# A change to a kernel

A Trainium2 kernel in raw Bass. Each change is traced through the code before it is run; then its result is given, and at the end why.

## The inputs

From the reference program:

~~~python
D_MODEL = 1024
BATCH = 1
SEQ = 256
DEPTH = 1
MEM_LEN = 256
HEAD_DIM = 64
LRU_WIDTH = D_MODEL // 2
LRU_BLOCKS = 8
LRU_BLOCK_W = LRU_WIDTH // LRU_BLOCKS
CONV_W = 4
LRU_C = 8.0
MOBA_HEADS = 4
MOBA_WIDTH = MOBA_HEADS * HEAD_DIM
MOBA_BLOCK = 256
MOBA_TOPK = 3
Q_CHUNK = 128
MEM_HEADS = 4
MEM_WIDTH = MEM_HEADS * HEAD_DIM
MIX_WIDTH = LRU_WIDTH + MOBA_WIDTH + MEM_WIDTH
IN_WIDTH = 2 * LRU_WIDTH + 3 * MOBA_WIDTH + MEM_WIDTH
D_FF = ((8 * D_MODEL // 3 + 127) // 128) * 128
NORM_EPS = 1e-6
DEPTH_2 = 2
CHUNK = 64
Q_BLOCK = 128
EPS = 1e-6
MAX_OFFSET = 4096
HG_HEADS = 4
HG_DK = 128
HG_DV = 128
HG_WIDTH = HG_HEADS * HG_DV
MLA_HEADS = 8
MLA_NOPE = 64
MLA_ROPE = 32
MLA_V = 64
MLA_Q_LORA = 384
MLA_KV_LORA = 256
MLA_DQK = MLA_NOPE + MLA_ROPE
MLA_WIDTH = MLA_HEADS * MLA_V
ROPE_BASE = 10000.0
N_EXPERTS = 16
N_GROUPS = 4
EXPERTS_PER_GROUP = N_EXPERTS // N_GROUPS
TOPK_GROUPS = 1
TOP_K = 2
D_EXPERT = 512
IN_COLS = int(sum(IN_SIZES))
_drawn_inputs = setup_inputs
def setup_inputs(seed=0):
    out = dict(first_inputs(seed))
    for name, value in second_inputs(seed + 1).items():
        if name != "x":
            out[name + "_2"] = value
    return out
def setup_inputs(seed=0):
    import zlib
    import numpy as np
    out = dict(_drawn_inputs(seed))
    spreads = {}
    factors = {'ffn1_norm': 3.167,
     'mix_norm': 4.784,
     'mem_norm': 8.0,
     'lru_a_b': 27.211,
     'lru_x_b': 21.348,
     'moba_q_norm': 6.528,
     'moba_k_norm': 4.124,
     'mem_q_norm': 5.165,
     'mem_k_norm': 8.0,
     'ffn2_norm': 3.191,
     'norm1_g_2': 4.068,
     'hg_lb_logits_2': 4.631,
     'hg_norm_g_2': 29.069,
     'q_norm_g_2': 21.704,
     'kv_norm_g_2': 19.268,
     'final_g_2': 8.724,
     'lru_conv_b': 3.359,
     'norm2_g_2': 8.0,
     'router_bias_2': 8.0}
    for name, (base, spread) in spreads.items():
        noise = np.random.default_rng([zlib.crc32(name.encode()), seed]).standard_normal(out[name].shape)
        drawn = base * np.exp(spread * noise) if base else spread * noise
        out[name] = __import__('jax').numpy.asarray(drawn.astype(out[name].dtype))
    for name, factor in factors.items():
        out[name] = (out[name] * factor).astype(out[name].dtype)
    return out
~~~

## The kernel

This version passes the check below. Parts that the changes do not touch are left out, as marked.

~~~python
from contextlib import ExitStack
import numpy as np
import concourse.bass as bass
from concourse import mybir
F32 = mybir.dt.float32
F32R = mybir.dt.float32r
I32 = mybir.dt.int32
U8 = mybir.dt.uint8
ALU = mybir.AluOpType
ACT = mybir.ActivationFunctionType
AX = mybir.AxisListType
P = 128
SEQ = 256
T = SEQ // P
D = 1024
KC = D // P
# ... lines 17 to 23 left out
HGH, DK = 4, 128
QL, KVL, ROPE, NOPE, MV = 384, 256, 32, 64, 64
MH = 8
DQK = NOPE + ROPE
NE, NG, EPG, DE = 16, 4, 4, 512
CHUNK = 64
FB = 256
RING = 6
TILE = 2048
# ... lines 33 to 36 left out
ADA = 6 * D
ADA_LOOP, ADA_EDGE = 1280, 512
ADA_OPS = 6 * KC
ARENA = 27200
PICKS = T * SEQ + P
# ... lines 42 to 50 stand in the diff
def ffn_pos(n, kind, c):
    if kind == "down":
        return 3 * n - 1 if c == n - 1 else 3 * c + 4
    off = {"gate": 0, "up": 1}[kind]
    return off if c == 0 else 3 * c - 1 + off
def build(nc, a):
    ctx = ExitStack()
    with ctx:
# ... lines 59 to 62 left out
        bank = [ctx.enter_context(nc.psum_tensor(f"bank{i}", [P, 512], F32)) for i in range(8)]
# ... lines 64 to 68 left out
        ring = sb("ring", [P, RING, TILE])
# ... lines 70 to 92 left out
        ranks = sb("ranks", [P, 3, NE])
# ... lines 94 to 96 left out
        fits = sb("fits", [P, 8], I32)
        by_slot = sb("by_slot", [P, 8])
        w_slot = by_slot[:, 0:1]
# ... lines 100 to 104 left out
        def view(at, *shape):
            n = int(np.prod(shape))
            assert at + n <= ARENA, (at, shape)
            v = arena[:, at:at + n]
            if len(shape) == 2:
                v = v.rearrange("p (a b) -> p a b", b=shape[1])
            if len(shape) == 3:
                v = v.rearrange("p (a b c) -> p a b c", b=shape[1], c=shape[2])
            if len(shape) == 4:
                v = v.rearrange("p (a b c d) -> p a b c d", b=shape[1], c=shape[2], d=shape[3])
            return v
# ... lines 116 to 185 left out
        tail_hi = rounded("tail_hi", 4096, 2, TILE)
# ... lines 187 to 191 left out
        h_full = tuple(z[:, :, :].rearrange("p a b -> p (a b)").rearrange("p (k s) -> p k s", k=4) for z in (small_a, small_b))
# ... lines 193 to 195 left out
        cb = view(0, NE, SEQ)
        sel = view(4096, NE, P)
        ep = view(6144, HGH * SEQ)
        combT = view(7168, SEQ)[0:NE, :]
# ... lines 200 to 205 stand in the diff
        own_off = view(7441, 1)
        own_rank = view(7442, 1)
        above = view(7456, NE)
        turned_order = view(7472, NE)
        order_i = view(7488, 2, NE).bitcast(I32)
        comb = view(7520, T, NE)
        combT_sparse = view(7552, SEQ)[0:NE, :]
        moe_hi = rounded("moe_hi", 10240, 3, TILE)
        xw_parts = (rounded("xw_hi", 25120, KC, P), rounded("xw_lo", 26144, KC, P))
# ... lines 215 to 220 left out
        posT = rounded("posT", 18432, SEQ)
        pos_bc = view(18688, NE, SEQ)
        pick = rounded("pick", 22784, T, PICKS)
        rt = dist[:, :, :].rearrange("p t (a b) -> p (t a) b", b=T * NE)
        slot_no = view(24064, T * NE)
        before = view(24096, P)
        slot_row = view(24224, PICKS)
        pick_own = view(24224, T, P)
        off_f = view(24880, 2, NE)
        own = view(24912, T * NE)
        own2 = view(24944, 3, T)
        fin = level_mask[:, :, :].rearrange("p a b -> p (a b)")
        sel_r = over("sel_r", hT_at, NE, P)
        hid, hidT_hi, hidT_lo = small_a[:, 1, :], hid_hi[:, 0, :], hid_hi[:, 1, :]
# ... lines 235 to 240 stand in the diff
        rows, row_loads = {}, []
        def param(tile, name, ap, n):
            at = sum(v[2] for v in rows.values() if v[0] == tile)
            rows[name] = (tile, at, n)
            row_loads.append((tile, at, n, ap))
# ... lines 246 to 270 left out
        def col(name, i=0, n=1):
            tile, at, _ = rows[name]
            return pcol[:, tile, at + i:at + i + n]
        stream, place, total = [], {}, 0
# ... lines 275 to 334 left out
        ring_full = [sem(f"ring_full{i}") for i in range(RING)]
        tiles_used = sem("tiles_used")
        ada_full = [sem(f"ada_full{n}") for n in range(2)]
        block = ctx.enter_context(nc.Block())
        def slot_view(pos, kind):
            w = ring[:, pos % RING, :]
            if kind == 3 * QL:
                return w[:, 0:3 * QL].rearrange("p (k n) -> p k n", k=3)
            if kind in (512, 1024):
                return w.rearrange("p (k n) -> p k n", n=kind)
# ... lines 345 to 354 stand in the diff
                return FIRST.index(kind)
            if e == 1 and kind in FIRST[0:4]:
                return 6 + FIRST.index(kind)
            if kind in ("d0", "d1"):
                return 6 * NE - 2 + ("d0", "d1").index(kind) if e == NE - 1 else 10 + 6 * (e - 1) + ORDER.index(kind)
            return 10 + 6 * (e - 2) + ORDER.index(kind)
        def wide_tile(kind, e):
            return 6 * WIDE.index(e) + FIRST.index(kind)
# ... lines 363 to 382 left out
        def _(sp):
            sp.dma_start(x[:, :, :], a["x"][0].rearrange("(t p) d -> p t d", p=P)).then_inc(s["x_in"], 16)
            sp.wait_ge(s["zeroed"], 1)
            for tile_, at, n, ap in row_loads[1::3]:
                sp.dma_start(prow[at:at + n, tile_, :], ap).then_inc(s["rows_in_hw"], 16)
# ... lines 388 to 391 left out
            def load(pos, src, i=0, step=RING):
                if not (isinstance(i, int) and pos < RING):
                    sp.wait_ge(tiles_used, step * i + (pos - RING + 1))
                n, k = src.shape[2], src.shape[1]
                dst = ring[:, pos % RING, 0:n * k].rearrange("p (k n) -> p k n", k=k)
                sp.dma_start(dst, src).then_inc(ring_full[pos % RING], 16)
            for entry in stream:
# ... lines 399 to 402 left out
                if len(entry) == 4:
# ... lines 404 to 417 left out
                        load(pos + tile_of("g0", p), half(gate, e, 0), i, STEP)
                        load(pos + tile_of("g1", p), half(gate, e, 1), i, STEP)
                        load(pos + tile_of("u1", p), half(up, e, 1), i, STEP)
                    def down_up(p, e, e_before, i=0):
                        load(pos + tile_of("u0", p), half(up, e, 0), i, STEP)
                        load(pos + tile_of("d0", p - 1), down_half(e_before, 0), i, STEP)
                        load(pos + tile_of("d1", p - 1), down_half(e_before, 1), i, STEP)
# ... lines 425 to 428 left out
                    with sp.Fori(0, (NE - 4) // TURN) as i:
                        before_, wide = expert_at(1, i), expert_at(2, i)
# ... lines 431 to 482 left out
        def _(pool):
            done = [0]
            def link(ins):
                done[0] += 1
                ins.then_inc(s["pool_chain"], 1)
                pool.wait_ge(s["pool_chain"], done[0])
            pool.wait_ge(s["zeroed"], 1)
            for tile_, at, n, ap in row_loads[2::3]:
                pool.dma_start(prow[at:at + n, tile_, :], ap).then_inc(s["rows_in"], 16)
# ... lines 492 to 494 left out
            pool.affine_select(out=ident[:, :], in_=ident[:, :], compare_op=ALU.not_equal, fill=1.0,
                               base=0, pattern=[[-1, P]], channel_multiplier=1).then_inc(s["ident"], 1)
# ... lines 497 to 502 left out
            for t in range(T):
                ins = pool.affine_select(out=dist[:, t, :], in_=dist[:, t, :], compare_op=ALU.is_ge, fill=-NEG,
                                         base=t * P, pattern=[[-1, SEQ]], channel_multiplier=1)
# ... lines 506 to 523 left out
            pool.wait_ge(s["silu"], 2)
            row = dict(channel_multiplier=0, allow_small_or_imprecise_dtypes=True)
            pool.iota(ranks[:, 0, :], [[-1, NE]], base=NE, **row)
            pool.iota(ranks[:, 1, :], [[1, NE]], base=0, **row)
            link(pool.memset(ranks[:, 2, 0:1], float(NE - 1)))
            for column, n in ((half_col, HALF), (quarter_col, QUART)):
# ... lines 530 to 539 stand in the diff
            upper = []
            for n, L in enumerate(LEVELS[:-1]):
                upper.append(level_mask[:, n, :].rearrange("p (m two c) -> p m two c", two=2, c=L)[:, :, 1, :])
                ins = pool.memset(upper[n], 1.0)
            link(ins)
            for n, L in enumerate(LEVELS[:-1]):
                ins = pool.affine_select(out=upper[n], in_=upper[n], compare_op=ALU.is_ge, fill=0.0,
                                         base=0, pattern=[[-2 * L, P // (2 * L)], [0, L]], channel_multiplier=1)
            link(ins)
            for n, L in enumerate(LEVELS[:-1]):
                pool.affine_select(out=upper[n], in_=upper[n], compare_op=ALU.is_ge, fill=0.0,
                                   base=L - 1, pattern=[[2 * L, P // (2 * L)], [0, L]], channel_multiplier=-1)
            link(pool.memset(level_mask[:, 7, :], 0.0))
            pool.affine_select(out=level_mask[:, 7, :], in_=level_mask[:, 7, :], compare_op=ALU.not_equal, fill=1.0,
                               base=0, pattern=[[-1, P]], channel_multiplier=1).then_inc(s["patterns"], 1)
# ... lines 555 to 568 left out
        def _(act):
            A = act.activation
            def used(name):
                pos = place[name[0]] + name[1] if isinstance(name, tuple) else place[name]
                act.wait_ge(tiles_used, pos + 1)
# ... lines 574 to 576 left out
            def norm(run, event, count, split=None, rows_first=False):
                squares[0] += 1
                act.wait_ge(s[event], count)
# ... lines 580 to 598 left out
            def every_token(l):
                pos0 = place[f"moe.{l}"]
                def step(e, i=0):
                    act.wait_ge(tiles_used, RING * i + (pos0 + tile_of("g1", e) + 1))
# ... lines 603 to 629 left out
            def split(name, after=None, halves=(0, 1)):
                pos, j = place[name], split_no[name]
                act.wait_ge(ring_full[pos % RING], 16 * (pos // RING + 1))
                used(after or split_tiles[j - 2])
                for half in halves:
                    c = slice(half * TILE // 2, (half + 1) * TILE // 2)
                    A(mix_hi(name)[:, c], ring[:, pos % RING, c], ACT.Copy).then_inc(s["mix_hi"], 1)
            def ffn_begin(name, halves=(0, 1)):
                pos = place[name]
                act.wait_ge(ring_full[pos % RING], 16 * (pos // RING + 1))
                for half in halves:
                    c = slice(half * TILE // 2, (half + 1) * TILE // 2)
                    A(w_hi[:, 0, c], ring[:, pos % RING, c], ACT.Copy).then_inc(s["w_hi"], 1)
            def ffn(name, n, base, between=None):
                pos0 = place[name]
                def split(i, q):
                    act.wait_ge(ring_full[(pos0 + q) % RING], 16 * i + 16 * ((pos0 + q) // RING + 1))
                    if q >= 2:
                        act.wait_ge(tiles_used, RING * i + (pos0 + q - 1))
                    for half in range(2):
                        c = slice(half * TILE // 2, (half + 1) * TILE // 2)
                        A(w_hi[:, q % 2, c], ring[:, (pos0 + q) % RING, c], ACT.Copy).then_inc(s["w_hi"], 1)
                def silu(i, c):
                    p = c % 2
                    act.wait_ge(tiles_used, RING * i + (pos0 + ffn_pos(n, "gate", c) + 1))
                    if base + c >= 2:
                        act.wait_ge(s["hidden"], 2 * i + (base + c - 1))
                    A(small_a[:, p, :], bank[4 + 2 * p][:, :], ACT.Silu).then_inc(s["silu"], 1)
                def hidden(i, c):
                    act.wait_ge(s["product"], 2 * i + (base + c + 1))
# ... lines 660 to 679 left out
            def sparse(l):
                pos0 = place[f"moe.{l}"]
                def consumed(kind, e, i=0):
                    act.wait_ge(tiles_used, STEP * i + (pos0 + tile_of(kind, e) + 1))
# ... lines 684 to 691 stand in the diff
                def expert_input(k):
# ... lines 693 to 702 stand in the diff
                    if e in WIDE:
                        A(pick_own, pick[:, :, bass.ds(off, P)].bitcast(F32), ACT.Copy).then_inc(s["pick_own"], 1)
                        A(xw_parts[0][:, :, :], xg[:, :, bass.ds(off, P)], ACT.Copy)
                        A(xw_wide, xg[:, :, bass.ds(off, P)], ACT.Copy).then_inc(s["wide_in"], 1)
                    else:
                        n = slots_of(e)
# ... lines 709 to 715 stand in the diff
                    if e:
                        act.wait_ge(s["m_prod"], TURN * i + (NE * l + e))
                    A(small_a[:, 0, 0:n], bank[4][:, 0:n], ACT.Silu).then_inc(s["m_silu"], 1)
                def hid_high(e, i=0):
                    act.wait_ge(s["m_hidT"], TURN * i + (NE * l + e + 1))
                    if e in WIDE:
                        A(hidT_hi, bank[4][:, :], ACT.Copy).then_inc(s["m_hid_hi"], 1)
                    else:
                        A(hidT_quarter if e in QUARTER else hidT_half, bank[4][:, 0:4 * slots_of(e)], ACT.Copy).then_inc(s["m_hid_hi"], 1)
                def ye_high(e, i=0):
                    consumed("d1", e, i)
                    if e:
                        act.wait_ge(s["scattered"], TURN * i + (NE * l + e))
                    if e in WIDE:
                        for half in range(2):
                            ins = A(ye_parts[:, 0, half * 512:(half + 1) * 512], bank[6 + half][:, :], ACT.Copy)
                    elif e in QUARTER:
                        ins = A(ye_quarter, bank[6][:, 0:SEQ], ACT.Copy)
                    else:
                        ins = A(ye_half, bank[6][:, :], ACT.Copy)
                    ins.then_inc(s["ye_hi"], 1)
                def pos_copies(b):
                    for n in range(4):
                        act.wait_ge(s["pos_bc"], 8 * l + 4 * b + n + 1)
                        A(pos_bc[:, 8 * b + 2 * n:8 * b + 2 * n + 2, :], two[n], ACT.Copy).then_inc(s["pos_out"], 1)
                def wide(e, i=0):
                    hi("g0", e, i)
                    ye_high(e - 1, i)
                    hi("g1", e, i)
                    hi("u1", e, i)
                    window(e + 1, i)
# ... lines 747 to 793 stand in the diff
                for r in rows_:
                    ins = A(dst[:, r, :], src(r), ACT.Exp, bias=stat[:, 4, r:r + 1], scale=scale,
                            accum_out=stat[:, 5, r:r + 1])
                return ins
            def gain(name, off=0):
                return lambda k: col(name, off + k)
            act.wait_ge(s["zeroed"], 1)
            for tile_, at, n, ap in row_loads[0::3]:
                act.dma_start(prow[at:at + n, tile_, :], ap).then_inc(s["rows_in_hw"], 16)
# ... lines 803 to 890 left out
            for l in range(LAYERS):
# ... lines 892 to 1007 left out
                        ins.then_inc(s["mT_act"], 1)
                split(f"w_out3.{l}", after=f"br_a1.{l}")
                norm(next(roots), "x", 7 + 4 * l, rows_first=True)
                turn(6 + 2 * l, hT, lambda k: modp[:, 1, k:k + 1], lambda k: modp[:, 0, k:k + 1])
# ... lines 1012 to 1023 stand in the diff
                    sparse(l)
                with act.Else():
                    every_token(l)
                    if l < LAYERS - 1:
# ... lines 1028 to 1031 left out
        def _(pe):
            mm, tr = pe.matmul, pe.transpose
            def landed(pos, i=0):
                pe.wait_ge(ring_full[pos % RING], 16 * i + 16 * (pos // RING + 1))
# ... lines 1036 to 1049 left out
            def by_feature(name, out, x_lo, turned=None):
# ... lines 1051 to 1062 left out
                ins.then_inc(tiles_used, 1)
            def by_token(name, out, x_lo):
# ... lines 1065 to 1071 left out
                ins.then_inc(tiles_used, 1)
            def rows_parts(name, l_parts, out, start, stop, half_done=None):
# ... lines 1074 to 1084 left out
                ins.then_inc(tiles_used, 1)
            def mem_product(name, out):
# ... lines 1087 to 1095 left out
                ins.then_inc(tiles_used, 1)
# ... lines 1097 to 1108 left out
            def every_token(l):
                pos0 = place[f"moe.{l}"]
                def rows(kind, e, out, kh, i=0):
                    at = pos0 + tile_of(kind, e)
# ... lines 1113 to 1140 left out
            def ffn(name, n, base, turned):
                pos0 = place[name]
                h_parts = (hT_hi, hT_lo)
                hid_parts = (hid_hi, hid_lo)
                def parts(i, q, kind):
                    pe.wait_ge(s["w_lo"], RING * i + (3 * base + q + 1))
                    return ring_tile(w_hi, q, kind), ring_tile(w_lo, pos0 + q, kind)
                def first(i, c, early=False):
                    p = c % 2
                    if base + c >= 2:
                        pe.wait_ge(s["hidden"], 2 * i + (base + c - 1))
                    for b, kind in enumerate(("gate", "up")):
# ... lines 1153 to 1163 left out
                        ins.then_inc(tiles_used, 1)
                def second(i, c, start=False, stop=False):
                    pe.wait_ge(s["hidden"], 2 * i + (base + c + 1))
# ... lines 1167 to 1176 left out
                    ins.then_inc(tiles_used, 1)
# ... lines 1178 to 1192 left out
            def sparse(l):
                pos0 = place[f"moe.{l}"]
                W6 = 6 * len(WIDE)
                def gather():
# ... lines 1197 to 1199 left out
                    for k in range(KC):
                        for n, (hl, t) in enumerate(((0, 0), (0, 1), (1, 0), (1, 1))):
                            ins = mm(IN_BANK[k][:, :], xn_parts[hl][:, t, k * P:(k + 1) * P], pick[:, t, 0:2 * SEQ],
                                     start=n == 0, stop=n == 3)
                        ins.then_inc(s["gathered"], 1)
                def parts(kind, e, n, i):
                    j = wide_tile(kind, e)
                    pe.wait_ge(s["moe_lo"], 6 * i + (W6 * l + j + 1))
                    return ring_tile(moe_hi, j, n), ring_tile(w_lo, pos0 + tile_of(kind, e), n)
                def whole(kind, e, n, i):
                    at = pos0 + tile_of(kind, e)
                    pe.wait_ge(ring_full[at % RING], 16 * TURN * i + 16 * (at // RING + 1))
# ... lines 1212 to 1232 stand in the diff
                            ins = mm(out[:, :], xw_parts[xp][:, 4 * kh + k, 0:P], w[wp][:, k, :],
                                     start=kh == 0 and k == 0 and m == 0, stop=kh == 1 and k == 3 and m == 2)
                    ins.then_inc(tiles_used, 1)
                def weights(e, i=0):
                    if e:
                        pe.wait_ge(s["pick_own"], TURN * i + ((NE - 1) * l + e))
                        if e - 1 in WIDE:
                            pe.wait_ge(s["m_hid_lo"], i + (len(WIDE) * l + WIDE.index(e - 1) + 1))
                        else:
# ... lines 1242 to 1251 stand in the diff
                    if e not in WIDE:
                        if e in QUARTER:
                            for kh, kind in enumerate(("d0", "d1")):
                                w = whole(kind, e, 1024, i)
                                for kk in range(2):
                                    for c in range(4):
                                        ins = mm(bank[6][c * QUART:(c + 1) * QUART, 0:SEQ],
                                                 hidT_quarter[:, (2 * kh + kk) * QUART:(2 * kh + kk + 1) * QUART],
                                                 w[:, kk, c * SEQ:(c + 1) * SEQ], start=kh == 0 and kk == 0, stop=kh == 1 and kk == 1)
                                ins.then_inc(tiles_used, 1)
                            return
                        h = hidT_half.rearrange("p (j s) -> p j s", j=2)
                        for kh, kind in enumerate(("d0", "d1")):
# ... lines 1265 to 1269 left out
                            ins.then_inc(tiles_used, 1)
                        return
                    pe.wait_ge(s["m_hid_lo"], i + (len(WIDE) * l + WIDE.index(e) + 1))
                    h = [z.rearrange("p (k s) -> p k s", k=4) for z in (hidT_hi, hidT_lo)]
                    for kh, kind in enumerate(("d0", "d1")):
# ... lines 1275 to 1280 left out
                        ins.then_inc(tiles_used, 1)
                def scatter(e, i=0, first=False, last=False):
                    pe.wait_ge(s["put"], TURN * i + (NE * l + e + 1))
                    pe.wait_ge(s["ye_hi"], TURN * i + (NE * l + e + 1))
                    if e in WIDE:
                        pe.wait_ge(s["ye_lo"], i + (len(WIDE) * l + WIDE.index(e) + 1))
                    if e in QUARTER:
                        for n in range(2):
# ... lines 1289 to 1295 left out
                            if n == 0:
                                ins.then_inc(s["put_round"], 1)
                                pe.wait_ge(s["put_round"], i + (len(QUARTER) * l + QUARTER.index(e) + 1))
# ... lines 1299 to 1313 left out
                def turn_hidden(e, i=0):
                    pe.wait_ge(s["m_prod"], TURN * i + (NE * l + e + 1))
# ... lines 1316 to 1318 left out
                def spread(b):
                    for n in range(4):
                        if b:
                            pe.wait_ge(s["pos_out"], 8 * l + n + 1)
# ... lines 1323 to 1326 left out
                def gate_up(e, i=0):
                    pe.wait_ge(s["w_slot"], TURN * i + (NE * l + e + 1))
# ... lines 1329 to 1496 left out
            for l in range(LAYERS):
# ... lines 1498 to 1543 left out
                def mla_scores(part):
                    for h in (range(MH), range(4), range(4, MH))[part]:
                        t, keys = (1, SEQ) if part else (0, P)
                        at = (h % 4 if part else h) * keys
# ... lines 1548 to 1620 left out
                for h in range(MH):
                    o, at = (h % 2) * MV, (h // 2 % 2) * SEQ
# ... lines 1623 to 1705 left out
        def _(v):
            done = [0]
            def link(ins):
                done[0] += 1
                ins.then_inc(s["dve_chain"], 1)
                v.wait_ge(s["dve_chain"], done[0])
            ts, tt, stt, cp = v.tensor_scalar, v.tensor_tensor, v.scalar_tensor_tensor, v.tensor_copy
# ... lines 1713 to 1763 left out
            def every_token(l):
                pos0 = place[f"moe.{l}"]
                def step(e, i=0):
                    v.wait_ge(s[f"full_act.{l}"], i + (e + 2))
                    v.wait_ge(tiles_used, RING * i + (pos0 + tile_of("u1", e) + 1))
# ... lines 1769 to 1804 left out
            def ffn_begin(name, base):
                slot = place[name] % RING
                for half in range(2):
                    v.wait_ge(s["w_hi"], 6 * base + half + 1)
# ... lines 1809 to 1811 left out
            def ffn(name, n, base, between=()):
                pos0 = place[name]
                def split(i, q):
                    for half in range(2):
                        v.wait_ge(s["w_hi"], 2 * RING * i + (2 * (3 * base + q) + half + 1))
# ... lines 1817 to 1820 left out
                def product(i, c):
                    p = c % 2
                    v.wait_ge(s["silu"], 2 * i + (base + c + 1))
                    v.wait_ge(tiles_used, RING * i + (pos0 + ffn_pos(n, "up", c) + 1))
                    tt(small_a[:, p, :], small_a[:, p, :], bank[5 + 2 * p][:, :], M).then_inc(s["product"], 1)
                def hidden(i, c):
                    p = c % 2
                    v.wait_ge(s["hid_hi"], 2 * i + (base + c + 1))
                    tt(hid_lo[:, p, :], small_a[:, p, :], hid_hi[:, p, :].bitcast(F32), ALU.subtract).then_inc(s["hidden"], 1)
# ... lines 1830 to 1873 left out
            def sparse(l):
                pos0 = place[f"moe.{l}"]
                def lo(kind, e, i=0):
                    slot, j = (pos0 + tile_of(kind, e)) % RING, wide_tile(kind, e)
                    for half in range(2):
                        v.wait_ge(s["moe_hi"], 12 * i + (12 * len(WIDE) * l + 2 * j + half + 1))
                        c = slice(half * TILE // 2, (half + 1) * TILE // 2)
                        ins = tt(w_lo[:, slot, c], ring[:, slot, c], moe_hi[:, j % 3, c].bitcast(F32), ALU.subtract)
                    ins.then_inc(s["moe_lo"], 1)
                def expert_input(k):
# ... lines 1884 to 1896 stand in the diff
                    cp(w_slot, bank[4][:, 0:1]).then_inc(s["w_slot"], 1)
                def product(e, i=0):
                    n = 4 * slots_of(e)
                    v.wait_ge(s["w_slot"], TURN * i + (NE * l + e + 1))
                    v.wait_ge(s["m_silu"], TURN * i + (NE * l + e + 1))
                    v.wait_ge(tiles_used, STEP * i + (pos0 + tile_of("u1", e) + 1))
                    stt(hid[:, 0:n], small_a[:, 0, 0:n], w_slot, bank[5][:, 0:n], M, M).then_inc(s["m_prod"], 1)
                def hid_low(e, i=0):
                    v.wait_ge(s["m_hid_hi"], TURN * i + (NE * l + e + 1))
                    tt(hidT_lo, bank[4][:, :], hidT_hi.bitcast(F32), ALU.subtract).then_inc(s["m_hid_lo"], 1)
                def puts(e, i=0):
                    if e:
                        v.wait_ge(s["scattered"], TURN * i + (NE * l + e))
                    else:
                        v.wait_ge(s["pos_out"], 8 * l + 8)
                    out, slots = (put[:, :], slot_col) if e in WIDE else (put_narrow, quarter_col if e in QUARTER else half_col)
                    ts(out, pos_bc[:, bass.ds(TURN * i + e, 1), :], slots, None, ALU.is_equal).then_inc(s["put"], 1)
                def ye_low(e, i=0):
                    v.wait_ge(s["ye_hi"], TURN * i + (NE * l + e + 1))
                    for half in range(2):
                        c = slice(half * 512, (half + 1) * 512)
                        ins = tt(ye_parts[:, 1, c], bank[6 + half][:, :], ye_parts[:, 0, c].bitcast(F32), ALU.subtract)
                    ins.then_inc(s["ye_lo"], 1)
                def wide(e, i=0):
                    weights(e, i)
                    puts(e - 1, i)
                    lo("g0", e, i)
                    lo("g1", e, i)
                    lo("u1", e, i)
# ... lines 1926 to 1955 stand in the diff
                cp(posT[0:NE, :], bank[0][0:NE, 0:SEQ]).then_inc(s["posT"], 1)
                cp(combT_sparse, bank[0][0:NE, SEQ:2 * SEQ]).then_inc(s["posT"], 1)
# ... lines 1958 to 1978 stand in the diff
                halves[0] += 1
                for t in range(T):
                    if t:
                        whole_done()
                    else:
                        v.wait_ge(s["acc_half"], halves[0])
                    for half in range(2):
                        xs = x[:, t, half * 512:(half + 1) * 512]
                        ins = stt(xs, out[2 * t + half][:, :], scale, xs, M, AD)
# ... lines 1988 to 2003 left out
            def modulation(l):
# ... lines 2005 to 2009 left out
                stt(modc[:, l, 32:40], modc[:, l, 32:40], 1.0, col("n2", 8 * l, 8), AD, M).then_inc(s["mod"], 1)
# ... lines 2011 to 2200 left out
            for l in range(LAYERS):
# ... lines 2202 to 2275 left out
                def span(n, L):
# ... lines 2277 to 2285 left out
                    else:
# ... lines 2287 to 2289 left out
                        wide = lambda z: z.broadcast_to([P, HGH, CHUNK])
# ... lines 2291 to 2387 left out
                tt(oaT_parts[1][:, :, :], oaT[:, :, :], oaT_parts[0][:, :, :].bitcast(F32), ALU.subtract).then_inc(s["oaT_lo"], 1)
# ... lines 2389 to 2458 left out
                link(stt(r(12), r(10), 2 * NEG, r(9), M, AD))
# ... lines 2460 to 2464 left out
                link(v.reciprocal(mx, mx))
                tt(r(15), r(13), mx.unsqueeze(2).broadcast_to([P, T, NE]), M).then_inc(s["combine"], 1)
                v.wait_ge(s["counts"], run)
                rows3 = lambda z: z.rearrange("p (t e) -> p t e", t=T)
                count = bank[1][:, 2 * NE:3 * NE]
# ... lines 2470 to 2483 stand in the diff
                v.tensor_reduce(own2[:, 0, :], rows3(own), AX.X, ALU.max)
                link(v.tensor_reduce(own2[:, 1, :], rows3(own), AX.X, AD))
                link(tt(own2[:, 2, :], own2[:, 1, :], own2[:, 0, :], ALU.subtract))
                for t in range(T):
                    ins = ts(pick[:, t, :], slot_row, own2[:, 0, t:t + 1], None, ALU.is_equal)
                link(ins)
                for t in range(T):
                    ins = stt(pick[:, t, :], slot_row, own2[:, 2, t:t + 1], pick[:, t, :].bitcast(F32), ALU.is_equal, AD)
# ... lines 2492 to 2497 left out
                ts(turned_order, ranks[:, 2, :], own_rank, None, ALU.is_equal).then_inc(s["routed"], 1)
# ... lines 2499 to 2501 left out
                v.wait_ge(s["fits"], run)
# ... lines 2503 to 2545 left out
~~~

## The check

Each version is built for the chip and then run in the instruction-level simulator with its race detector on. The run must end, and the outputs must be finite and agree with the reference within bounds. A version can fail by a data race, a semaphore race, a deadlock, NaN or inf, wrong values, a read of memory that it has not written, or a refusal by the build. The simulator fills memory that was never written with NaN and refuses most reads of bytes that still belong to an earlier tile. The race detector takes semaphore waits and drains, with what follows from them, as order. Queue order serves between TensorE's matmuls and transposes, except in the row-tile case below; on another engine it does not order a compute instruction's write after an earlier compute instruction's read, whatever the distance. It also counts as data races, when nothing orders them, two engines on one PSUM bank and 32-partition quadrant, reads included; two matmuls from different row tiles of one tiling mode into one bank and quadrant; and two Pool instructions in which different Q7 cores both read or both write the same 16 partitions, the cores being counted from each operand's start partition. A wait on an engine's compute instruction covers its earlier compute instructions. Most reads of SBUF or PSUM bytes last written under another tensor's name are refused, padding included.

## Change 1, to the kernel above

~~~diff
--- before.py
+++ after.py
@@ -42,9 +42,9 @@
 ORDER = ("u0", "d0", "d1", "g0", "g1", "u1")
 FIRST = ("u0", "g0", "g1", "u1", "d0", "d1")
 HALF, QUART = P // 2, P // 4
-WIDE = (0, 2, 5, 8, 11, 14)
-NARROW = tuple(p for p in range(NE) if p not in WIDE)
-QUARTER = (3, 6, 9, 12, 15)
+WIDE = (3, 6, 9, 12)
+NARROW = tuple(p for p in range(1, NE) if p not in WIDE)
+QUARTER = (2, 5, 8, 11, 14, 15)
 N_HALF = len(NARROW) - len(QUARTER)
 TURN = 3
 STEP = 6 * TURN
@@ -200,6 +200,7 @@
         xg = view(0, KC, PICKS)
         xw_quarter = view(5120, KC, QUART)
         xw_half = view(5632, KC, HALF)
+        xw_last = view(5632, KC, QUART)
         xw_wide = view(6144, KC, P)
         key = view(7424, NE)
         own_key = view(7440, 1)
@@ -235,6 +236,10 @@
         hidT_half, hidT_quarter = small_b[:, 0, 0:SEQ], small_b[:, 0, 0:P]
         def slots_of(e):
             return P if e in WIDE else QUART if e in QUARTER else HALF
+        def input_of(e):
+            if e == 0:
+                return xg[:, :, 0:HALF]
+            return xw_half if e not in QUARTER else xw_last if e == NE - 1 else xw_quarter
         acc = bank[0:4]
         IN_BANK = [bank[n] for n in (4, 5, 0, 1, 2, 3, 6, 7)]
         two = [b[:, :].rearrange("p (a c) -> p a c", a=2) for b in bank]
@@ -345,10 +350,10 @@
             return w[:, 0:KC * kind].rearrange("p (k n) -> p k n", k=KC)
         MIX_STEP = dict(lru_xb=1, qkn=2, qk_dve=3, mem_pT_out=4, lru_m2=5, mix_lru=6)
         SLOT_COUNTS = dict(
-            act=(("xg_act", KC // 2), ("moe_hi", 12 * len(WIDE) - 4), ("pick_own", NE - 1),
-                 ("wide_in", len(WIDE) + 1), ("narrow_in", len(NARROW)), ("m_silu", NE), ("m_hid_hi", NE), ("ye_hi", NE), ("pos_out", NE // 2)),
+            act=(("xg_act", KC // 2), ("moe_hi", 12 * len(WIDE)), ("pick_own", NE - 1),
+                 ("wide_in", len(WIDE)), ("narrow_in", len(NARROW)), ("m_silu", NE), ("m_hid_hi", NE), ("ye_hi", NE), ("pos_out", NE // 2)),
             pe=(("gathered", KC), ("pos_turned", 2), ("pos_bc", NE // 2), ("w_psum", NE), ("m_hidT", NE), ("scattered", NE), ("put_round", len(QUARTER))),
-            v=(("xg_dve", KC // 2), ("moe_lo", 6 * len(WIDE)), ("wide_lo", len(WIDE) + 1), ("posT", 4), ("w_slot", NE),
+            v=(("xg_dve", KC // 2), ("moe_lo", 6 * len(WIDE)), ("wide_lo", len(WIDE)), ("posT", 4), ("w_slot", NE),
                ("m_prod", NE), ("m_hid_lo", len(WIDE)), ("put", NE), ("ye_lo", len(WIDE))))
         def tile_of(kind, e):
             if e == 0:
@@ -530,10 +535,12 @@
                 for g in range(P // n):
                     link(pool.iota(column[g * n:(g + 1) * n, :], [[0, 1]], base=0, channel_multiplier=1,
                                    allow_small_or_imprecise_dtypes=True))
-            n_wide = len(WIDE) - 1
+            n_wide = len(WIDE)
             pool.memset(ranks[:, 2, 1:2], float(n_wide))
-            for p, first in ((2, 0), (3, n_wide + N_HALF), (4, n_wide + 1)):
-                pool.iota(ranks[:, 2, p::TURN], [[1, len(range(p, NE, TURN))]], base=first, **row)
+            for p, first in ((2, n_wide + N_HALF), (3, 0), (4, n_wide + 1)):
+                ins = pool.iota(ranks[:, 2, p::TURN], [[1, len(range(p, NE, TURN))]], base=first, **row)
+            link(ins)
+            pool.memset(ranks[:, 2, NE - 1:NE], float(NE - 2))
             pool.memset(level_mask[:, 0:7, :], 0.0)
             link(pool.memset(chunk_seg[:, :], 1.0))
             pool.memset(chunk_seg[:, :].rearrange("p (m c) -> p m c", c=CHUNK)[:, :, 0:1], 0.0)
@@ -684,8 +691,10 @@
                 def hi(kind, e, i=0):
                     at, j = pos0 + tile_of(kind, e), wide_tile(kind, e)
                     act.wait_ge(ring_full[at % RING], 16 * TURN * i + 16 * (at // RING + 1))
-                    if j >= 3:
-                        consumed(FIRST[(j - 3) % 6], WIDE[(j - 3) // 6], i)
+                    if j % 6 >= 3:
+                        consumed(FIRST[j % 6 - 3], e, i)
+                    else:
+                        act.wait_ge(tiles_used, STEP * i + (pos0 + tile_of(FIRST[j % 6 + 3], e) + 1 - STEP))
                     for half in range(2):
                         c = slice(half * TILE // 2, (half + 1) * TILE // 2)
                         A(moe_hi[:, j % 3, c], ring[:, at % RING, c], ACT.Copy).then_inc(s["moe_hi"], 1)
@@ -693,10 +702,6 @@
                     act.wait_ge(s["gathered"], KC * l + k + 1)
                     A(xg[:, k, 0:2 * SEQ], IN_BANK[k][:, :], ACT.Identity, scale=modp[:, 1, k:k + 1],
                       bias=modp[:, 0, k:k + 1]).then_inc(s["xg_act"], 1)
-                def first_input(kh):
-                    act.wait_ge(s["xg_act"], (KC // 2) * l + 2 * kh + 2)
-                    act.wait_ge(s["xg_dve"], (KC // 2) * l + 2 * kh + 2)
-                    A(xw_parts[0][:, 4 * kh:4 * kh + 4, :], xg[:, 4 * kh:4 * kh + 4, 0:P], ACT.Copy).then_inc(s["wide_in"], 1)
                 def window(e, i=0):
                     off = act.value_load(order_i[0:1, 1, bass.ds(TURN * i + e, 1)], min_val=0, max_val=T * SEQ)
                     act.wait_ge(s["w_psum"], TURN * i + (NE * l + e))
@@ -709,7 +714,7 @@
                         A(pick_own.rearrange("p t (a s) -> p t a s", s=n),
                           pick[:, :, bass.ds(off, n)].bitcast(F32).unsqueeze(2).broadcast_to([P, T, P // n, n]),
                           ACT.Copy).then_inc(s["pick_own"], 1)
-                        A(xw_quarter if e in QUARTER else xw_half, xg[:, :, bass.ds(off, n)], ACT.Copy).then_inc(s["narrow_in"], 1)
+                        A(input_of(e), xg[:, :, bass.ds(off, n)], ACT.Copy).then_inc(s["narrow_in"], 1)
                 def silu(e, i=0):
                     n = 4 * slots_of(e)
                     consumed("g1", e, i)
@@ -747,47 +752,38 @@
                     silu(e, i)
                     hi("d0", e, i)
                     hid_high(e, i)
-                def narrow_behind_wide(e, i=0):
+                def half_behind_wide(e, i=0):
                     hi("d1", e - 1, i)
+                    ye_high(e - 1, i)
+                    window(e + 1, i)
+                    silu(e, i)
+                    hid_high(e, i)
+                def quarter(e, i=0):
                     ye_high(e - 1, i)
                     if e < NE - 1:
                         window(e + 1, i)
                     silu(e, i)
+                    if e + 1 in WIDE:
+                        hi("u0", e + 1, i)
                     hid_high(e, i)
-                def narrow_behind_narrow(e, i=0):
-                    ye_high(e - 1, i)
-                    window(e + 1, i)
-                    silu(e, i)
-                    hi("u0", e + 1, i)
-                    hid_high(e, i)
-                for k in (0, 2):
+                for k in (0, 2, 4, 6):
                     expert_input(k)
-                first_input(0)
-                for k in (4, 6):
-                    expert_input(k)
-                first_input(1)
-                act.wait_ge(s["gathered"], KC * (l + 1))
-                hi("g1", 0)
-                hi("u1", 0)
                 act.wait_ge(s["order"], l + 1)
                 window(1)
                 silu(0)
-                hi("d0", 0)
                 pos_copies(0)
                 hid_high(0)
-                hi("d1", 0)
                 pos_copies(1)
                 ye_high(0)
                 window(2)
                 silu(1)
-                hi("u0", 2)
                 hid_high(1)
                 with act.Fori(0, (NE - 4) // TURN) as i:
-                    wide(2, i)
-                    narrow_behind_wide(3, i)
-                    narrow_behind_narrow(4, i)
-                wide(14)
-                narrow_behind_wide(15)
+                    quarter(2, i)
+                    wide(3, i)
+                    half_behind_wide(4, i)
+                quarter(14)
+                quarter(15)
                 ye_high(15)
             def softmax_exp(event, run, src, dst, rows_, scale):
                 act.wait_ge(s[event], run)
@@ -1012,12 +1008,6 @@
                 A(xn_parts[0][:, :, :], xn[:, :, :], ACT.Copy).then_inc(s["xn_hi"], 1)
                 act.wait_ge(s["logits"], run)
                 A(rt[:, 0, :], bank[2][:, 0:T * NE], ACT.Sigmoid).then_inc(s["scores"], 1)
-                for q in range(2):
-                    at = place[f"moe.{l}"] + q
-                    act.wait_ge(ring_full[at % RING], 16 * (at // RING + 1))
-                    for half in range(2):
-                        c = slice(half * TILE // 2, (half + 1) * TILE // 2)
-                        A(moe_hi[:, q, c], ring[:, at % RING, c], ACT.Copy).then_inc(s["moe_hi"], 1)
                 act.wait_ge(s["fits"], run)
                 fits_ = act.value_load(fits[0:1, 0:1], min_val=0, max_val=1)
                 with act.If(fits_):
@@ -1212,21 +1202,20 @@
                     return ring_tile(ring, at, n)
                 def rows(kind, e, out, kh, i=0):
                     if e not in WIDE:
-                        n = NARROW.index(e)
-                        pe.wait_ge(s["narrow_in"], 2 * i + (len(NARROW) * l + n + 1))
+                        if e:
+                            pe.wait_ge(s["narrow_in"], 2 * i + (len(NARROW) * l + NARROW.index(e) + 1))
+                        else:
+                            pe.wait_ge(s["xg_act"], (KC // 2) * l + 2 * kh + 2)
+                            pe.wait_ge(s["xg_dve"], (KC // 2) * l + 2 * kh + 2)
                         w = whole(kind, e, 512, i)
-                        m, xw = slots_of(e), xw_quarter if e in QUARTER else xw_half
+                        m, xw = slots_of(e), input_of(e)
                         for k in range(4):
                             for c in range(P // m):
                                 ins = mm(out[c * m:(c + 1) * m, 0:4 * m], xw[:, 4 * kh + k, :],
                                          w[:, k, c * 4 * m:(c + 1) * 4 * m], start=kh == 0 and k == 0, stop=kh == 1 and k == 3)
                         ins.then_inc(tiles_used, 1)
                         return
-                    if e:
-                        n = WIDE.index(e)
-                        pe.wait_ge(s["wide_lo"], i + ((len(WIDE) + 1) * l + n + 2))
-                    else:
-                        pe.wait_ge(s["wide_lo"], (len(WIDE) + 1) * l + kh + 1)
+                    pe.wait_ge(s["wide_lo"], i + (len(WIDE) * l + WIDE.index(e) + 1))
                     w = parts(kind, e, 512, i)
                     for k in range(4):
                         for m, (xp, wp) in enumerate(PARTS):
@@ -1242,10 +1231,11 @@
                             pe.wait_ge(s["m_hid_hi"], TURN * i + (NE * l + e))
                     for t in range(T):
                         if e:
-                            p, c = pick_own[:, t, :], comb[:, t, bass.ds(TURN * i + e, 1)]
+                            ins = mm(bank[4][:, 0:1], pick_own[:, t, :], comb[:, t, bass.ds(TURN * i + e, 1)], start=t == 0, stop=t == T - 1)
                         else:
-                            p, c = pick[:, t, 0:P].bitcast(F32), rt[:, 15, t * NE:t * NE + 1]
-                        ins = mm(bank[4][:, 0:1], p, c, start=t == 0, stop=t == T - 1)
+                            for c in range(2):
+                                ins = mm(bank[4][c * HALF:(c + 1) * HALF, 0:1], pick[:, t, 0:HALF].bitcast(F32),
+                                         rt[:, 15, t * NE:t * NE + 1], start=t == 0, stop=t == T - 1)
                     ins.then_inc(s["w_psum"], 1)
                 def down(e, i=0):
                     pe.wait_ge(s["m_hid_hi"], TURN * i + (NE * l + e + 1))
@@ -1884,13 +1874,8 @@
                     v.wait_ge(s["gathered"], KC * l + k + 1)
                     ts(xg[:, k, 0:2 * SEQ], IN_BANK[k][:, :], modp[:, 1, k:k + 1], modp[:, 0, k:k + 1], M, AD)\
                         .then_inc(s["xg_dve"], 1)
-                def first_input(kh):
-                    v.wait_ge(s["wide_in"], (len(WIDE) + 1) * l + kh + 1)
-                    v.wait_ge(s["xg_dve"], (KC // 2) * l + 2 * kh + 2)
-                    c = slice(4 * kh, 4 * kh + 4)
-                    tt(xw_parts[1][:, c, :], xg[:, c, 0:P], xw_parts[0][:, c, :].bitcast(F32), ALU.subtract).then_inc(s["wide_lo"], 1)
                 def wide_input(e, i=0):
-                    v.wait_ge(s["wide_in"], i + ((len(WIDE) + 1) * l + WIDE.index(e) + 2))
+                    v.wait_ge(s["wide_in"], i + (len(WIDE) * l + WIDE.index(e) + 1))
                     tt(xw_parts[1][:, :, :], xw_wide, xw_parts[0][:, :, :].bitcast(F32), ALU.subtract).then_inc(s["wide_lo"], 1)
                 def weights(e, i=0):
                     v.wait_ge(s["w_psum"], TURN * i + (NE * l + e + 1))
@@ -1926,30 +1911,24 @@
                     product(e, i)
                     lo("d0", e, i)
                     hid_low(e, i)
-                def narrow_behind_wide(e, i=0):
+                def half_behind_wide(e, i=0):
                     weights(e, i)
                     lo("d1", e - 1, i)
                     puts(e - 1, i)
                     ye_low(e - 1, i)
                     product(e, i)
-                def narrow_behind_narrow(e, i=0):
+                def quarter(e, i=0):
                     weights(e, i)
                     puts(e - 1, i)
-                    wide_input(e + 1, i)
+                    if e + 1 in WIDE:
+                        wide_input(e + 1, i)
                     product(e, i)
-                    lo("u0", e + 1, i)
-                lo("u0", 0)
-                for k in (1, 3):
+                    if e + 1 in WIDE:
+                        lo("u0", e + 1, i)
+                for k in (1, 3, 5, 7):
                     expert_input(k)
-                lo("g0", 0)
-                first_input(0)
-                for k in (5, 7):
-                    expert_input(k)
-                first_input(1)
                 weights(0)
                 order_row(bank[6])
-                lo("g1", 0)
-                lo("u1", 0)
                 v.wait_ge(s["routed"], 3 * l + 3)
                 cp(sel_r[0:NE, :, :], turned_order[0:NE, :].unsqueeze(2).broadcast_to([NE, NE, P])).then_inc(s["posT"], 1)
                 v.wait_ge(s["pos_turned"], 3 * l + 2)
@@ -1958,21 +1937,15 @@
                 v.wait_ge(s["pos_turned"], 3 * l + 3)
                 cp(comb.rearrange("p t e -> p (t e)"), bank[7][:, 0:T * NE]).then_inc(s["posT"], 1)
                 product(0)
-                lo("d0", 0)
-                hid_low(0)
-                lo("d1", 0)
                 weights(1)
                 puts(0)
-                ye_low(0)
-                wide_input(2)
                 product(1)
-                lo("u0", 2)
                 with v.Fori(0, (NE - 4) // TURN) as i:
-                    wide(2, i)
-                    narrow_behind_wide(3, i)
-                    narrow_behind_narrow(4, i)
-                wide(14)
-                narrow_behind_wide(15)
+                    quarter(2, i)
+                    wide(3, i)
+                    half_behind_wide(4, i)
+                quarter(14)
+                quarter(15)
                 puts(NE - 1)
             halves = [0]
             def add_to_x(scale, whole_done, out=acc):
@@ -2470,14 +2443,14 @@
                 most = rt[:, 5, 0:8]
                 v.max(most, count[:, 1:NE])
                 link(v.tensor_tensor_scan(off_f[:, 0, :], ones[:, 0:NE], count, 0.0, M, AD))
-                tt(rt[:, 5, 8:9], most[:, 0:1], count[:, 0:1], ALU.max)
+                tt(rt[:, 5, 8:9], most[:, len(WIDE):len(WIDE) + 1], count[:, 0:1], ALU.max)
                 ts(rt[:, 5, 16:16 + NE - 1], count[:, 1:NE], float(QUART), None, ALU.is_gt)
                 link(tt(off_f[:, 1, :], off_f[:, 0, :], count, ALU.subtract))
                 v.tensor_reduce(rt[:, 5, 10:11], rt[:, 5, 16:16 + NE - 1], AX.X, AD)
-                ts(rt[:, 5, 9:10], rt[:, 5, 8:9], float(P), None, ALU.is_le)
+                ts(rt[:, 5, 9:10], most[:, 0:1], float(P), None, ALU.is_le)
                 link(stt(rows3(own), rows3(bank[1][:, 0:2 * NE]), 1.0, off_f[:, 1:2, :].broadcast_to([P, T, NE]), AD, AD))
-                link(stt(rt[:, 5, 11:12], rt[:, 5, 10:11], float(len(WIDE) - 1 + N_HALF), rt[:, 5, 9:10], ALU.is_le, M))
-                stt(fits[:, 0:1], most[:, len(WIDE) - 1:len(WIDE)], float(HALF), rt[:, 5, 11:12], ALU.is_le, M).then_inc(s["fits"], 1)
+                link(stt(rt[:, 5, 11:12], rt[:, 5, 10:11], float(len(WIDE) + N_HALF), rt[:, 5, 9:10], ALU.is_le, M))
+                stt(fits[:, 0:1], rt[:, 5, 8:9], float(HALF), rt[:, 5, 11:12], ALU.is_le, M).then_inc(s["fits"], 1)
                 stt(key[:, 1:NE], count[:, 1:NE], float(NE), rank[:, 1:NE], M, AD)
                 tt(own, own, rt[:, 14, :], M)
                 link(stt(slot_no, bank[1][:, 0:2 * NE], 1.0, rt[:, 14, :], AD, M))
~~~

### Trace

1. Hunks in diff order.
- Constants: `WIDE=(3,6,9,12)`, `NARROW`= 1,2,4,5,7,8,10,11,13,14,15 (11 entries), `QUARTER=(2,5,8,11,14,15)`, so `N_HALF`=5 (1,4,7,10,13). Expert 0 is a half, outside `NARROW`.
- `xw_last` at arena 5632; `input_of`.
- `SLOT_COUNTS`: `moe_hi` 48, `wide_in` 4, `wide_lo` 4.
- Pool: `ranks[:,2,:]`.
- Act: `hi` waits, `first_input` gone, `window`, bodies and prologue; the two early `moe_hi` copies before the `If` gone.
- PE: `rows` and `weights` for e=0 (banks 4, 5).
- DVE: `first_input` gone, `wide_in` base, bodies and prologue.
- DVE: the `fits` test.

2. Do the positions match the bodies? The loop has (16-4)//3 = 4 trips: quarter 2,5,8,11; wide 3,6,9,12; half 4,7,10,13; then 14 and 15, both quarter. Inside the loop `e+1 in WIDE` is tested on static e=2, true; for 14 and 15 it is false. Kinds agree on every trip.

3. Ranks. Slot 0 is 15 and slot 1 is 4. `p=2` gives 2,5,8,11,14 = 9..13. `p=3` gives 3,6,9,12,15 = 0..4. `p=4` gives 4,7,10,13 = 5..8. The memset makes slot 15 equal 14. All of 0..15 appear once. Does that memset race with the iota that wrote 4 there? `link(ins)` waits on the `p=4` iota, and a wait on a compute instruction covers the engine's earlier compute instructions, so the p=3 write is finished.

4. `fits`. Top count ≤128 (`most[:,0:1]`), `max(most[4], count0)` ≤ 64, and at most 4+5=9 counts above 32. Rank 4 is the first half and rank 9 the first quarter, so limits and positions agree. `most` is followed by a linked scan; `rt[8]` and `rt[16:31]` by the linked `off_f`; `rt[9]`, `rt[10]` by the linked `own`; `rt[11]` is linked. A draw that misses these limits goes to the every-token branch.

5. Act counts per layer. `window` runs for 1, 2, then 3,4,5 per trip up to 14, then 15 from `quarter(14)`: 15 `pick_own`, 4 `wide_in`, 11 `narrow_in`. `moe_hi`: u0 in `quarter`, g0,g1,u1,d0 in `wide`, d1 in the half: 6×2×4=48; the `-4` went with the removed copies. `ye_high`: 0, 1..14, 15, making 16. All match `SLOT_COUNTS`.

6. Waits. `narrow_in` is `2*i + NARROW.index(e)+1`: e=2 →2, e=4 →3; trip 1 e=5 →4 (its loop base, index 1, gives 2+2=4); e=13 →9; 14 →10; 15 →11. `wide_lo` and `wide_in` are i+1, reaching 4. `moe_lo` is 6i+j+1, ending at 24. `put_round` gives 1..4 for the loop, 5 for 14, 6 for 15. These agree with the order of increments.

7. `hi` slot reuse, three slots. j=0 waits for u1 of the previous wide: `tile_of("u1",3)`=21, so pos0+4 on trip 0 (long past) and pos0+22 on trip 1, which is u1 of expert 3. j=1, 2 wait for d0, d1 likewise; j=3,4,5 wait for u0, g0, g1 of the same expert. u1 needs u0, issued earlier by PE; d0 and d1 come after `silu`. No cycle shows.

8. `xw_last`, 8*32=256 words at 5632..5888, lies in `xw_half` (5632..6144). `window(15)` runs in `quarter(14)`. Could PE still read expert 13? `window` waits `w_psum` ≥ 15, so `weights(14)` is done; it waited `m_hid_hi` of 13, which follows that expert's gate and up products. `xw_quarter`, still being read by 14, is not touched.

9. Expert 0 input. `xg[:, :, 0:HALF]` is fp32, K=128, M=64, beside fp32 `ring`; legal. kh=0 waits `xg_act` and `xg_dve` at 2, covering k=0..3 and the evacuation of banks 4 and 5; kh=1 waits 4. Every reader has its writer.

10. `weights(0)`: two matmuls per t into bank 4 partitions 0..63 and 64..127, column 0. Does the second `start` clear the first group? The Trainium skill's PSUM page puts the zero region at bank × written quadrants; these differ, so t=1 accumulates properly. `product` needs slot p%64 on partition p, which the two copies provide.

11. Removed waits. The old `first_input` made Act wait on `xg_act` and `xg_dve`; now `window(1)` reads all eight `xg` rows, four written by Act itself and four by DVE. DVE's are covered: `order_row` follows `expert_input(7)` on DVE, taking `order` as its increment. For Act's k=4 and k=6, is a completion carried back? The `order` chain passes through PE's write of bank 6, which is `IN_BANK[6]`, read by Act's k=6. In the former kernel that PE write had to come before g1(0), since DVE's `lo("g1",0)` stood behind `order_row`; and `gate_up` waits `w_slot` before g0. So the PE write most likely sits ahead of `gate_up(0)` with its own wait on `xg_act`, which also orders `window(1)`. Those PE lines are left out, so this stays the main doubt.

12. The removed Act wait on `gathered` guarded early writes of `moe_hi` slot 2. The first `moe_hi` write is now `hi("u0",3)`, behind `window(3)` and `w_psum` 3, hence after the gather.

13. Prologue. Act: `silu(0)`, position copies, `hid_high(0)`, `ye_high(0)`. DVE: `product(0)`, `weights(1)`, `puts(0)`, `product(1)`. PE's `weights(1)` now waits `m_hid_hi` because 0 is not in `WIDE`. `down(0)` takes the half path into bank 6, after `hid_high(0)`, itself after `order`, so DVE has read bank 6. `puts(0)` uses `half_col` after `pos_out` 8. No wait lacks a producer.

14. Two quarters in a row: `hidT_quarter` for 15 follows `m_hidT` 16, after `down(14)` given the tile order d0, d1, then g0; `ye_quarter` waits `scattered` 15; `scatter(15)` waits `put` 16, itself behind `scattered` 15, so its row tiles do not meet those of 14.

15. `scatter(0, first=True)` now takes the half path, whose lines are left out; whether they honour `first` cannot be read. The signature is common to all kinds, and no printed line contradicts it.

16. Weighing. No printed line gives a fault: counts, slots, ranks and fit limits agree. The riskiest new access is `window(1)` reading `xg` without Act's own wait; `act.wait_ge(s["order"], l + 1)` closes it if PE's bank 6 write is guarded as bank 6 needs. If it is not, a data race would come first. The half scatter is a lesser doubt. A pass is the forecast.

Verdict before the run: it passes the check (chance of passing: 72 in 100).

### Result

The version passed the check. It also gave the right result on a Trainium2 chip.

## Why change 1 passed

A near version failed with a data race:

~~~text
RaceCondition: Single-core race (core 0)
WRITE(sb_arena) without proper synchronization with prior op READ(sb_arena) which is PE instruction #5767, but this WRITE is only synchronized with PE instructions through #5763.
Prior Instruction I-6983 :  PE Matmult out=[dt.float32@bank4_set+49152:[[512, 32], [1, 128]]] in=[dt.float32@sb_ring_set+6528:[[12288, 128], [1, 128]], dt.float32@sb_arena_set+5120:[[27200, 128], [1, 32]]] start_tensor_calc=True stop_tensor_calc=False tile_size=(128, 32) tile_position=(0, 96) 
[cut]
~~~

From that version to this one:

~~~diff
--- before.py
+++ after.py
@@ -201,4 +201,5 @@
         xw_quarter = view(5120, KC, QUART)
         xw_half = view(5632, KC, HALF)
+        xw_last = view(5632, KC, QUART)
         xw_wide = view(6144, KC, P)
         key = view(7424, NE)
@@ -236,4 +237,8 @@
         def slots_of(e):
             return P if e in WIDE else QUART if e in QUARTER else HALF
+        def input_of(e):
+            if e == 0:
+                return xg[:, :, 0:HALF]
+            return xw_half if e not in QUARTER else xw_last if e == NE - 1 else xw_quarter
         acc = bank[0:4]
         IN_BANK = [bank[n] for n in (4, 5, 0, 1, 2, 3, 6, 7)]
@@ -710,5 +715,5 @@
                           pick[:, :, bass.ds(off, n)].bitcast(F32).unsqueeze(2).broadcast_to([P, T, P // n, n]),
                           ACT.Copy).then_inc(s["pick_own"], 1)
-                        A(xw_quarter if e in QUARTER else xw_half, xg[:, :, bass.ds(off, n)], ACT.Copy).then_inc(s["narrow_in"], 1)
+                        A(input_of(e), xg[:, :, bass.ds(off, n)], ACT.Copy).then_inc(s["narrow_in"], 1)
                 def silu(e, i=0):
                     n = 4 * slots_of(e)
@@ -1204,5 +1209,5 @@
                             pe.wait_ge(s["xg_dve"], (KC // 2) * l + 2 * kh + 2)
                         w = whole(kind, e, 512, i)
-                        m, xw = slots_of(e), xw_quarter if e in QUARTER else xw_half if e else xg[:, :, 0:HALF]
+                        m, xw = slots_of(e), input_of(e)
                         for k in range(4):
                             for c in range(P // m):
~~~

The riskiest place is the end of the expert order. 14 and 15 are now two quarter experts in a row, and Act's `window(15)`, called inside `quarter(14)`, copies 15's input while PE may still be multiplying with 14's. `window(15)` waits for `w_psum` 15, which `weights(14)` posts. `gate_up` waits for `w_slot`, which DVE posts after `w_psum`, so 14's `g0`, `g1` and `u1` products, which `ORDER` puts after 13's `d0` and `d1`, come later than that wait covers.

The near version put both inputs in `xw_quarter`. Its message fits: the matmul reads 32 columns at arena 5120 into bank 4 at tile position (0, 96), a quarter product, and the write is ordered only through PE #5763, not #5767. The part of the message printed here does not name the writer; since the lines that differ move only 15's input, it is `window(15)`'s copy.

Here `input_of(15)` is `xw_last`, words 5632 to 5888, inside `xw_half`. Expert 13 read that last, and `weights(14)` waits for `m_hid_hi` 14, which 13 posts after its gate and up products. Before the change, consecutive narrow experts were always a quarter followed by a half, so neighbours never shared a buffer. The rule comes from the code's semaphores and the message.

The trace in hindsight. Step 8 decided it: it asked about overwriting an input still being read, named `w_psum` ≥ 15 and `m_hid_hi` of 13, and saw that 14 keeps `xw_quarter`. Step 16, though, ranked `window(1)` as riskiest, while the near run shows the `xw_last` lines were the sharper place.

Steps 11 and 13 rest on left-out lines (`order_row` and PE's bank 6 write), step 12 on why the `gathered` wait was there, and step 15 on the half scatter. The pass settles those doubts for the simulator's race detector; the right result on the chip shows only that run.

To carry over. When a reordering puts two experts of one size next to each other, check that the prefetch of the next input does not write the buffer the current one still reads, by finding which PE instructions the prefetch's wait really covers.
